# A change to a kernel

A Trainium2 kernel in raw Bass. Each change is traced through the code before it is run; then its result is given, and at the end why.

## The inputs

From the reference program:

~~~python
D_MODEL = 1024
BATCH = 1
SEQ = 256
DEPTH = 2
MEM_LEN = 256
EPS = 1e-6
CONV_A_WIDTH = D_MODEL // 2
CONV_A_KERNEL = 31
DIL_PATTERNS = ((128, 1), (512, 4), (2048, 16))
DIL_GROUPS = len(DIL_PATTERNS)
DIL_HEADS = 4
DIL_HEAD_DIM = 64
DIL_WIDTH = DIL_GROUPS * DIL_HEADS * DIL_HEAD_DIM
DIL_OUT = DIL_HEADS * DIL_HEAD_DIM
BLOCK = 128
SC_WIDTH = D_MODEL // 2
SC_KERNEL = 3
N_BRANCH = 3
OFF_A = 0
OFF_Q = OFF_A + 2 * CONV_A_WIDTH
OFF_K = OFF_Q + DIL_WIDTH
OFF_V = OFF_K + DIL_WIDTH
OFF_CB = OFF_V + DIL_WIDTH
OFF_CC = OFF_CB + SC_WIDTH
OFF_CH = OFF_CC + SC_WIDTH
OFF_G = OFF_CH + SC_WIDTH
N_IN = OFF_G + N_BRANCH * D_MODEL
XATTN_HEADS = 4
XATTN_HEAD_DIM = D_MODEL // XATTN_HEADS
D_FF = ((8 * D_MODEL // 3 + 255) // 256) * 256
N_EXPERTS = 8
TOP_K = 2
MOE_FF = 7 * D_MODEL // 2
N_DENSE = (DEPTH + 1) // 2
N_MOE = DEPTH // 2
kernel_name = "hybrid_conv_dilated_shortconv_moe_block"
_drawn_inputs = setup_inputs
def setup_inputs(seed: int = 0) -> dict:
    key = jax.random.key(seed)
    ks = iter(jax.random.split(key, 40))
    def nrm(shape, scale):
        return jax.random.normal(next(ks), shape, jnp.float32) * scale
    def gain(shape):
        return 1.0 + nrm(shape, 0.02)
    L = DEPTH
    return {
        "x": nrm((BATCH, SEQ, D_MODEL), 1.0),
        "mem": nrm((BATCH, MEM_LEN, D_MODEL), 1.0),
        "norm_mix_g": gain((L, D_MODEL)),
        "w_in": nrm((L, D_MODEL, N_IN), D_MODEL ** -0.5),
        "b_in": nrm((L, N_IN), 0.02),
        "a_conv_w": nrm((L, CONV_A_KERNEL, CONV_A_WIDTH), CONV_A_KERNEL ** -0.5),
        "a_conv_b": nrm((L, CONV_A_WIDTH), 0.02),
        "a_ln_g": gain((L, CONV_A_WIDTH)),
        "a_ln_b": nrm((L, CONV_A_WIDTH), 0.02),
        "a_w_out": nrm((L, CONV_A_WIDTH, D_MODEL), CONV_A_WIDTH ** -0.5),
        "b_w_out": nrm((L, DIL_OUT, D_MODEL), DIL_OUT ** -0.5),
        "c_conv_w": nrm((L, SC_KERNEL, SC_WIDTH), SC_KERNEL ** -0.5),
        "c_w_out": nrm((L, SC_WIDTH, D_MODEL), SC_WIDTH ** -0.5),
        "w_o": nrm((L, D_MODEL, D_MODEL), D_MODEL ** -0.5),
        "norm_x_g": gain((L, D_MODEL)),
        "norm_mem_g": gain((L, D_MODEL)),
        "xq_w": nrm((L, D_MODEL, D_MODEL), D_MODEL ** -0.5),
        "xk_w": nrm((L, D_MODEL, D_MODEL), D_MODEL ** -0.5),
        "xv_w": nrm((L, D_MODEL, D_MODEL), D_MODEL ** -0.5),
        "xo_w": nrm((L, D_MODEL, D_MODEL), D_MODEL ** -0.5),
        "norm_ffn_g": gain((L, D_MODEL)),
        "ffn_w1": nrm((N_DENSE, D_MODEL, D_FF), D_MODEL ** -0.5),
        "ffn_w3": nrm((N_DENSE, D_MODEL, D_FF), D_MODEL ** -0.5),
        "ffn_w2": nrm((N_DENSE, D_FF, D_MODEL), D_FF ** -0.5),
        "moe_router": nrm((N_MOE, D_MODEL, N_EXPERTS), D_MODEL ** -0.5),
        "moe_w1": nrm((N_MOE, N_EXPERTS, D_MODEL, MOE_FF), D_MODEL ** -0.5),
        "moe_w3": nrm((N_MOE, N_EXPERTS, D_MODEL, MOE_FF), D_MODEL ** -0.5),
        "moe_w2": nrm((N_MOE, N_EXPERTS, MOE_FF, D_MODEL), MOE_FF ** -0.5),
        "final_g": gain((D_MODEL,)),
    }
def setup_inputs(seed=0):
    import zlib
    import numpy as np
    out = dict(_drawn_inputs(seed))
    spreads = {}
    factors = {'a_ln_b': 2.807,
     'norm_x_g': 5.042,
     'norm_mem_g': 4.225,
     'final_g': 7.495,
     'norm_ffn_g': 3.41}
    for name, (base, spread) in spreads.items():
        noise = np.random.default_rng([zlib.crc32(name.encode()), seed]).standard_normal(out[name].shape)
        drawn = base * np.exp(spread * noise) if base else spread * noise
        out[name] = __import__('jax').numpy.asarray(drawn.astype(out[name].dtype))
    for name, factor in factors.items():
        out[name] = (out[name] * factor).astype(out[name].dtype)
    return out
~~~

## The kernel

This version passes the check below. Parts that the changes do not touch are left out, as marked.

~~~python
import concourse.bass as bass
from concourse import mybir
from contextlib import ExitStack
F32 = mybir.dt.float32
F32R = mybir.dt.float32r
BF16 = mybir.dt.bfloat16
U32 = mybir.dt.uint32
I32 = mybir.dt.int32
ALU = mybir.AluOpType
ACT = mybir.ActivationFunctionType
AX = mybir.AxisListType
P = 128
D = 1024
S = 256
DB = D // P
TB = S // P
# ... lines 17 to 21 left out
GROUPS, HEADS, DH = 3, 4, 64
# ... lines 23 to 25 left out
NE, EFF = 8, 3584
FSTEPS = EFF // 512
SLOTS = 128
RAW, SPLIT = 6, 3
# ... lines 30 to 38 left out
AT = {what: c for c, what in enumerate(PLAN)}
IN_BLOCK = {"aval": 0, "agate": 2, "q": 4, "k": 7, "v": 10, "cb": 13, "cc": 15, "ch": 17, "ga": 19, "gb": 23, "gc": 27}
C_FFN = len(PLAN)
HEAD_AT = [10, 13, 16, 19]
OT_AT = 23
CONV_C_AT = {17: (0, 1), 20: (2, 3)}
C_AT = 21
LN_AT = (29, 31)
# ... lines 47 to 53 stand in the diff
EXTRA = MOE + NE * PER_E - EXTRAS
SUMMED = (1, 2, 4, 5)
G_MIX, G_X, G_MEM, G_FFN, A_CB, A_LG, A_LB, C_CW = 0, 16, 32, 48, 64, 72, 80, 88
def trunk(nc, x, mem, norm_mix_g, b_in, a_conv_w, a_conv_b, a_ln_g, a_ln_b, c_conv_w, norm_x_g, norm_mem_g,
          norm_ffn_g, moe_router, final_g, stream, out):
    with ExitStack() as ctx:
        def sb(name, shape, dt=F32):
            return ctx.enter_context(nc.sbuf_tensor(name, shape, dt))
        def sem(name):
            return ctx.enter_context(nc.semaphore(name))
        raw = sb("raw", [P, RAW, CW])
# ... lines 65 to 68 left out
        xT = sb("xT", [P, DB, S])
# ... lines 70 to 72 left out
        ident = sb("ident", [P, P])
# ... lines 74 to 78 left out
        bank = [ctx.enter_context(nc.psum_tensor(f"bank{i}", [P, 512], F32)) for i in range(8)]
        def u(at, *shape):
            size = 1
            for s_ in shape:
                size *= s_
            ap = U[:, at:at + size]
            if len(shape) == 2:
                return ap.rearrange("p (a b) -> p a b", a=shape[0])
            if len(shape) == 3:
                return ap.rearrange("p (a b c) -> p a b c", a=shape[0], b=shape[1])
            return ap
# ... lines 90 to 114 left out
        vx = u(8192, TB, D)
        probx = u(10240, XH * TB, S)
        pTx = u(12288, XH * TB, S)
        m_hi, m_lo = v(0, DB, S), v(2048, DB, S)
# ... lines 119 to 121 left out
        zeros = zerosf.bitcast(BF16)
        htok = u(4096, TB, D)
        sel = u(6144, TB, NE, SLOTS)
        wsel = u(8448, TB, NE, SLOTS)
# ... lines 126 to 138 stand in the diff
        iota8 = rt[:, 616:624]
        cntu = sb("cntu", [P, 1], U32)
        eT_hi, eT_lo = v(0, 512), v(512, 512)
        he_hi, he_lo = v(2048, D), v(3072, D)
        xin = u(4096, TB, D)
        min_ = memhat[:].rearrange("p a b -> p (a b)").rearrange("p (t d) -> p t d", t=TB)
        msq = u(9856, DB, S)
        prow = u(8192, 4, P)
        dist = U[:, 8704:8960].bitcast(I32)
        rest = U[:, 8960:9216].bitcast(I32)
        ban = u(9216, 2, S)
# ... lines 150 to 155 stand in the diff
        hi_ready = sem("hi_ready")
        lo_ready = sem("lo_ready")
        w_used = sem("w_used")
        in_par, in_x, in_mem, in_vb, in_rt = (sem(s_) for s_ in ("in_par", "in_x", "in_mem", "in_vb", "in_rt"))
        const = sem("const")
        rt_const = sem("rt_const")
# ... lines 162 to 182 left out
        ln_xc, ln_sq, ln_rt, ln_y = (sem(s_) for s_ in ("ln_xc", "ln_sq", "ln_rt", "ln_y"))
        a_f, a_hi_s, a_lo_s = sem("a_f"), sem("a_hi_s"), sem("a_lo_s")
        sc_done, mx_ready, pr_ready, pt_done, pT_ready, pv_done, o_ready = (
            sem(s_) for s_ in ("sc_done", "mx_ready", "pr_ready", "pt_done", "pT_ready", "pv_done", "o_ready"))
        oT_done, o_hi_s, o_lo_s = sem("oT_done"), sem("o_hi_s"), sem("o_lo_s")
        mg_hi_s, mg_lo_s = sem("mg_hi_s"), sem("mg_lo_s")
        xs_done, xm_ready, xp_ready, xn_ready, xpt_done, xpT_ready, xpv_done, xo_hi_s, xo_lo_s = (
            sem(s_) for s_ in ("xs_done", "xm_ready", "xp_ready", "xn_ready", "xpt_done", "xpT_ready",
# ... lines 191 to 194 left out
        rl_done, ht_done, ht_ready, rl_ready, re_ready, route = (
            sem(s_) for s_ in ("rl_done", "ht_done", "ht_ready", "rl_ready", "re_ready", "route"))
        mk_ready, cnt_done, count_ready, sel0_ready, sel_ready, wt_done, wt_ready = (
            sem(s_) for s_ in ("mk_ready", "cnt_done", "count_ready", "sel0_ready", "sel_ready", "wt_done", "wt_ready"))
        ga_done, he_hi_s, he_lo_s, e_silu, e_g, e_tr, e_hi, e_lo, y_ev, y_sc, y_add = (
# ... lines 200 to 205 stand in the diff
            sem(s_) for s_ in ("fo_done", "fo_sq", "fo_ms", "fo_rt", "fo_ready", "out_sent"))
        dve_own = sem("dve_own")
        round_own = sem("round_own")
        block = ctx.enter_context(nc.Block())
# ... lines 210 to 216 left out
        def landed(n):
            if EXTRA <= n < EXTRA + EXTRAS:
                return extra[n - EXTRA], w_extra[n - EXTRA], 16
            at, times = slot(n, int(n > EXTRA))
# ... lines 221 to 225 left out
        def taken(n):
# ... lines 227 to 230 left out
            mine = by_vector(n)
# ... lines 232 to 237 left out
        def _(sp):
            def load(at, src, wait=None, words=CW):
                if wait is not None:
                    sp.wait_ge(lo_ready, wait)
                sp.dma_start(raw[:, at, 0:words], src[:, 0:words]).then_inc(w_raw[at], 16)
# ... lines 243 to 247 left out
            for lay in range(LAYERS):
                b = BASE[lay]
                for c, (what, i) in enumerate(PLAN):
                    n = b + c
                    if c == RAW:
# ... lines 253 to 257 left out
                        sp.dma_start(vbias, b_in[lay:lay + 1, 2560:3328].to_broadcast([P, 768])).then_inc(in_vb, 16)
# ... lines 259 to 268 left out
            def experts(r):
                first = MOE + NE * PER_E * r
                def fetch(e, c):
# ... lines 272 to 277 left out
                    else:
                        at, _ = slot(first + c, r)
# ... lines 280 to 314 left out
            sp.dma_start(gfin, final_g.rearrange("(a d) -> a d", a=1).to_broadcast([P, D])).then_inc(in_fin, 16)
# ... lines 316 to 322 left out
        def _(gp):
            gp.memset(small[:, 32:33], EPS).then_inc(const, 1)
            gp.memset(ident[:], 0.0).then_inc(const, 1)
            gp.memset(ones[:], 1.0 / D).then_inc(const, 1)
            gp.iota(dist, pattern=[[-1, S]], base=P, channel_multiplier=1).then_inc(const, 1)
            gp.wait_ge(const, 4)
            gp.affine_select(out=ident[:], in_=ident[:], compare_op=ALU.not_equal, fill=1.0, base=0,
                             pattern=[[-1, P]], channel_multiplier=1).then_inc(const, 1)
            for lay in range(LAYERS):
                b = BASE[lay]
                if lay:
                    gp.wait_ge(h_lo_s, 16)
                else:
                    gp.wait_ge(tr_done, 5)
                gp.memset(apad[:, :, 0:KA - 1], 0.0).then_inc(pads, 1)
                gp.memset(cpad[:, :, 0:KC - 1], 0.0).then_inc(pads, 1)
                if lay == 0:
                    for k in range(4):
                        gp.wait_ge(msq_ready, k + 1)
                        gp.tensor_tensor(msq[:, 2 * k, :], msq[:, 2 * k, :], msq[:, 2 * k + 1, :], ALU.add).then_inc(msq_sum, 1)
                for branch, (out_, gate) in enumerate((("cout", "gc"), ("bout", "gb"), ("aout", "ga"))):
                    for i in range(4):
                        later = max(AT[out_, i // 2], AT[gate, i])
                        s_, val = taken(b + later)
                        gp.wait_ge(s_, val)
                        yb, mb, gb = Y[:, 2 * i:2 * i + 2, :], merged[:, 2 * i:2 * i + 2, :], sg[:, i % 2, :, :]
                        if branch == 0:
                            gp.tensor_tensor(mb, mb, yb, ALU.mult).then_inc(gated, 1)
                        else:
                            gp.tensor_tensor(yb, gb, yb, ALU.mult).then_inc(product, 1)
                            gp.wait_ge(product, 8 * lay + 4 * (branch - 1) + i + 1)
                            gp.tensor_tensor(mb, mb, yb, ALU.add).then_inc(gated, 1)
                for q in (3 * lay + 1, 3 * lay + 2):
                    sums = 5 * SUMMED.index(q)
                    for pair in range(3):
                        gp.wait_ge(sq_ready, 4 * q + pair + 1)
                        gp.tensor_tensor(sq[:, 2 * pair, :], sq[:, 2 * pair, :], sq[:, 2 * pair + 1, :], ALU.add)\
                          .then_inc(sq_sum, 1)
                        if pair:
                            gp.wait_ge(sq_sum, sums + 2 * pair)
                            gp.tensor_tensor(sq[:, 0, :], sq[:, 0, :], sq[:, 2 * pair, :], ALU.add).then_inc(sq_sum, 1)
            gp.wait_ge(hf_ready, 24)
            gp.iota(iota, pattern=[[1, P]], base=0, channel_multiplier=0,
                    allow_small_or_imprecise_dtypes=True).then_inc(rt_const, 1)
            gp.iota(iota8, pattern=[[1, NE]], base=0, channel_multiplier=0,
                    allow_small_or_imprecise_dtypes=True).then_inc(rt_const, 1)
            gp.memset(allone, 1.0).then_inc(rt_const, 1)
# ... lines 370 to 377 stand in the diff
                act.wait_ge(arrived, value)
                if used is not None:
                    act.wait_ge(w_used, used)
                act.activation(whi[:, n % SPLIT, 0:words], src[:, 0:words], ACT.Copy).then_inc(hi_ready, 1)
            def split(n):
                split_at(*landed(n), n, n - SPLIT + 1 if n >= SPLIT else None, used_words(n))
# ... lines 384 to 394 left out
            def norm_hi(q):
                for pair in range(4):
                    act.wait_ge(hf_ready, 4 * q + pair + 1)
                    act.activation(h_hl[:, 0, 2 * pair:2 * pair + 2, :], hf[:, 2 * pair:2 * pair + 2, :],
                                   ACT.Copy).then_inc(h_hi_s, 1)
# ... lines 400 to 403 left out
            for at, src in ((G_MIX, norm_mix_g), (G_X, norm_x_g), (G_MEM, norm_mem_g), (G_FFN, norm_ffn_g),
                            (A_CB, a_conv_b), (A_LG, a_ln_g), (A_LB, a_ln_b)):
                m = src.shape[0] * src.shape[1] // P
                act.dma_start(prow[at:at + m, 3, :], src.rearrange("l (c p) -> (l c) p", p=P)).then_inc(in_par, 16)
# ... lines 408 to 415 left out
            act.activation(par[:, 3, 0:112], bank[0][:, 384:496], ACT.Copy).then_inc(par_ready, 1)
# ... lines 417 to 437 left out
            def head_pT(lay, h):
# ... lines 439 to 441 left out
                act.activation(pT1[:, 2, :], bank[6][:, 0:256], ACT.Copy).then_inc(pT_ready, 1)
            def post(n):
# ... lines 444 to 471 left out
                elif what in ("xk", "xq", "xv"):
# ... lines 473 to 475 left out
                    act.activation(dst, src, ACT.Copy).then_inc(out_act, 1)
# ... lines 477 to 480 left out
                if n == 0:
                    act.wait_ge(tr_done, 9)
                    for k in range(4):
                        act.activation(memhat[:, 2 * k:2 * k + 2, :], bank[4 + k][:].rearrange("p (a b) -> p a b", a=2),
                                       ACT.Copy).then_inc(mT_ready, 1)
# ... lines 486 to 492 left out
                if c == C_AT:
                    act.wait_ge(c_f, lay + 1)
                    act.activation(c_hi, cacc, ACT.Copy).then_inc(c_hi_s, 1)
# ... lines 496 to 498 left out
                if c == LN_AT[1]:
# ... lines 500 to 503 left out
                    for k in range(AB):
                        ins = act.activation(asq[:, k, :], aacc[:, k, :], ACT.Silu,
                                             scale=par[:, 3, A_LG + 4 * lay + k:A_LG + 4 * lay + k + 1],
# ... lines 507 to 509 left out
                    act.activation(a_hi, asq, ACT.Copy).then_inc(a_hi_s, 1)
# ... lines 511 to 516 left out
                if c == OT_AT:
                    act.wait_ge(oT_done, lay + 1)
                    act.activation(o_hi, bank[4][:].rearrange("p (a b) -> p a b", a=2), ACT.Copy).then_inc(o_hi_s, 1)
                if c == MEM_AT[1]:
                    for half in range(2):
                        act.wait_ge(mf_ready, 2 * lay + half + 1)
                        act.activation(m_hi[:, 4 * half:4 * half + 4, :], hf[:, 4 * half:4 * half + 4, :],
                                       ACT.Copy).then_inc(m_hi_s, 1)
                if c == AT["ga", 3]:
                    for pair in range(4):
                        act.wait_ge(gated, 12 * lay + 8 + pair + 1)
                        act.activation(h_hl[:, 0, 2 * pair:2 * pair + 2, :], merged[:, 2 * pair:2 * pair + 2, :],
                                       ACT.Copy).then_inc(mg_hi_s, 1)
# ... lines 530 to 540 left out
                if c == AT["xv", 2]:
                    for i in range(4):
                        act.wait_ge(xpt_done, 4 * lay + i + 1)
                        act.activation(pTx[:, 2 * i:2 * i + 2, :], bank[4 + i][:].rearrange("p (a b) -> p a b", a=2),
                                       ACT.Copy).then_inc(xpT_ready, 1)
                if c == AT["xv", 3]:
                    for i in range(4):
                        act.wait_ge(xpv_done, 4 * lay + i + 1)
                        act.activation(h_hl[:, 0, 2 * i:2 * i + 2, :], bank[4 + i][:].rearrange("p (a b) -> p a b", a=2),
                                       ACT.Copy).then_inc(xo_hi_s, 1)
# ... lines 551 to 555 left out
            def ffn_act(i, j, f0):
# ... lines 557 to 559 left out
                act.activation(g_hi[:, j, :], gf[:, j, :], ACT.Copy).then_inc(g_hi_s, 1)
            for lay in range(LAYERS):
# ... lines 562 to 590 left out
                else:
                    for n in range(MOE - SPLIT, MOE):
                        post(n)
                        split(n + SPLIT)
            act.activation(small[:, 34:35], small[:, 32:33], ACT.Exp)
            for i in range(4):
                act.wait_ge(ht_done, i + 1)
                act.activation(htok[:, i // 2, 512 * (i % 2):512 * (i % 2) + 512], bank[i][:], ACT.Copy)\
                   .then_inc(ht_ready, 1)
# ... lines 600 to 605 stand in the diff
                def gathered(count):
                    act.wait_ge(ga_done, count)
                    for k in range(2):
                        ins = act.activation(he_hi[:, 512 * k:512 * k + 512], bank[2 + k][:], ACT.Copy)
                    ins.then_inc(he_hi_s, 1)
                def transposed(count):
                    act.wait_ge(e_tr, count)
                    act.activation(eT_hi, bank[6][:], ACT.Copy).then_inc(e_hi, 1)
# ... lines 614 to 626 stand in the diff
                    for c in range(SPLIT, PER_E + SPLIT):
                        for f in range(FSTEPS):
                            w1b = 1 if f == 0 else 6 * f - 1
                            if c == w1b + SPLIT:
# ... lines 631 to 634 left out
                            if f and c == w1b + SPLIT:
                                transposed(k_e + f)
                        if c == PER_E:
                            transposed(k_e + FSTEPS)
                            if last:
                                before_root()
                            else:
# ... lines 642 to 650 stand in the diff
                            if last:
                                split(n_e + c)
                            else:
                                at, times = slot(n0, r)
                                split_at(raw[:, at, :], w_raw[at], PER_E // RAW * 16 * e + 16 * times, n0, n_e + c - SPLIT + 1)
# ... lines 656 to 675 left out
        def _(dve):
            own = [0]
            def mine(ins):
                own[0] += 1
                ins.then_inc(dve_own, 1)
            def settled():
                dve.wait_ge(dve_own, own[0])
            def split_at(src, n, value, words=CW):
                dve.wait_ge(hi_ready, value)
                dve.tensor_tensor(wlo[:, n % SPLIT, 0:words], src[:, 0:words],
                                  whi[:, n % SPLIT, 0:words].bitcast(F32), ALU.subtract).then_inc(lo_ready, 1)
# ... lines 687 to 743 left out
            def conv_c_ops(lay, blocks):
                for k in range(KC):
                    for c in blocks:
                        at = C_CW + 12 * lay + 4 * k + c
# ... lines 748 to 756 left out
            def head_mask(lay, h):
# ... lines 758 to 769 left out
                dve.tensor_scalar(small[:, 0:2], small[:, 2:4], -1.0, None, ALU.mult).then_inc(mx_ready, 1)
# ... lines 771 to 778 left out
            def post(n):
# ... lines 780 to 784 left out
                if what in ("aval", "ch"):
                    s_, val = taken(n - 1)
                    dve.wait_ge(s_, val)
                    dve.wait_ge(pads, 2 * (lay + 1))
                    for k in range(2):
                        at = 2 * i + k
# ... lines 791 to 808 left out
                if c in (AT["aval", 1], AT["ch", 0] + 1, AT["ch", 1] + 1):
                    s_, val = taken(b + AT["aval", 1] if c < 10 else b + AT["ch", 0] if c < 18 else b + AT["ch", 1])
# ... lines 811 to 819 left out
                if c == C_AT:
                    dve.wait_ge(conv_c, taps[1])
                    s_, val = taken(b + AT["cb", 1])
# ... lines 823 to 829 left out
                if c == LN_AT[0]:
                    dve.wait_ge(ln_st, 2 * lay + 1)
                    dve.scalar_tensor_tensor(aacc, bank[ln_bank(b + LN_AT[0] + 1)][:, 0:256].unsqueeze(1).to_broadcast([P, AB, S]),
                                             -float(D) / AW, aacc, op0=ALU.mult, op1=ALU.add).then_inc(ln_xc, 1)
                if c == LN_AT[1]:
# ... lines 835 to 837 left out
                    dve.tensor_tensor(aacc, aacc, rstd[:].unsqueeze(1).to_broadcast([P, AB, S]), ALU.mult).then_inc(ln_y, 1)
# ... lines 839 to 844 left out
                if c == MEM_AT[0]:
                    settled()
                    for half in range(2):
                        for k in range(4 * half, 4 * half + 4):
                            at = G_MEM + 8 * lay + k
# ... lines 850 to 865 left out
                if c == AT["xv", 0]:
                    for i in range(4):
# ... lines 868 to 871 left out
                        dve.tensor_scalar(small[:, 8 + 2 * i:10 + 2 * i], small[:, 24 + 2 * i:26 + 2 * i], -1.0 / 16, None,
                                          ALU.mult).then_inc(xm_ready, 2)
# ... lines 874 to 890 left out
            def ffn_dve(i, j):
                dve.wait_ge(silu_s, i + 1)
                dve.tensor_tensor(gf[:, j, :], bank[2 * j + 1][:], sil[:, j, :], ALU.mult).then_inc(g_s, 1)
# ... lines 894 to 941 left out
            dve.tensor_copy(idxf, idxu[:]).then_inc(rl_ready, 1)
            dve.wait_ge(rl_ready, 1)
            dve.wait_ge(rt_const, 4)
# ... lines 945 to 948 left out
            dve.tensor_tensor(msk, oh0, oh1, ALU.add).then_inc(mk_ready, 1)
# ... lines 950 to 956 left out
            def weights():
                dve.wait_ge(re_ready, 1)
                mine(dve.tensor_scalar(wts[:, 4:6], wts[:, 2:4], 1.0, None, ALU.add))
                settled()
                mine(dve.reciprocal(wts[:, 6:8], wts[:, 4:6]))
                settled()
                mine(dve.tensor_tensor(wts[:, 8:10], wts[:, 2:4], wts[:, 6:8], ALU.mult))
                for b in range(TB):
                    mine(dve.tensor_scalar(comb[:, b, :], oh0[:, b, :], wts[:, 6 + b:7 + b], None, ALU.mult))
                settled()
                for b in range(TB):
# ... lines 968 to 975 stand in the diff
                    ins = dve.tensor_scalar(sel[:, b, 0, :], iota, posr[:, b, 0:1], None, ALU.is_equal)
                ins.then_inc(sel0_ready, 1)
                if r == 0:
                    weights()
                for b in range(TB):
                    ins = dve.tensor_tensor(sel[:, b, 1:NE, :], iota.unsqueeze(1).to_broadcast([P, NE - 1, SLOTS]),
                                            posr[:, b, 1:NE].unsqueeze(2).to_broadcast([P, NE - 1, SLOTS]), ALU.is_equal)
# ... lines 983 to 992 stand in the diff
                        ins = dve.tensor_tensor(he_lo[:, 512 * k:512 * k + 512], bank[2 + k][:],
                                                he_hi[:, 512 * k:512 * k + 512].bitcast(F32), ALU.subtract)
                    ins.then_inc(he_lo_s, 1)
# ... lines 996 to 998 left out
                def scattered(count, q):
                    dve.wait_ge(y_sc, count)
                    xb = xT[:, 2 * q:2 * q + 2, :]
                    dve.tensor_tensor(xb, bank[7][:].rearrange("p (a b) -> p a b", a=2), xb, ALU.add).then_inc(y_add, 1)
                if r:
# ... lines 1004 to 1009 stand in the diff
                        for f in range(FSTEPS):
                            w1b = 1 if f == 0 else 6 * f - 1
                            w3b = w1b + 2
                            if f and c == w1b + SPLIT:
                                transposed(k_e + f)
                            if c == w3b + SPLIT:
# ... lines 1016 to 1031 stand in the diff
                                split(first + PER_E * e + c)
                            else:
                                split_at(raw[:, slot(n0, r)[0], :], n0, PER_E * e + n0 + 1)
                with dve.Fori(0, NE - 1) as e:
                    body(e, False)
                body(NE - 1, True)
            settled()
            experts(0)
            most = dve.value_load(cntu[0:1, 0:1])
            with dve.If(most > SLOTS):
# ... lines 1042 to 1045 left out
            for t in range(TB):
# ... lines 1047 to 1052 left out
                for i in range(2):
                    dve.scalar_tensor_tensor(yout[:, t, 512 * i:512 * i + 512], bank[FINAL_BANK[2 * t + i]][:],
                                             small[:, 6 + t:7 + t], gfin[:, 512 * i:512 * i + 512],
                                             op0=ALU.mult, op1=ALU.mult).then_inc(fo_ready, 1)
        @block.tensor
        def _(pe):
# ... lines 1059 to 1067 left out
            def free(n):
                lay, c = local(n)
                if c >= 2:
                    s_, val = taken(n - 2)
                    pe.wait_ge(s_, val)
# ... lines 1073 to 1138 left out
            def scores(lay, h):
                if h == 0:
                    s_, val = taken(BASE[lay] + AT["k", 2])
                    pe.wait_ge(s_, val)
# ... lines 1143 to 1158 left out
            def weigh(lay, h):
                k = 4 * lay + h
                pe.wait_ge(pT_ready, k + 1)
                if h == 0:
                    s_, val = taken(BASE[lay] + AT["v", 2])
                    pe.wait_ge(s_, val)
                for g in range(GROUPS):
                    at = 256 * g + DH * h
                    pe.matmul(bank[7][:, 0:64], pT0[:, g, :], vtok[:, 0, at:at + DH], start=g == 0, stop=g == GROUPS - 1)
                for g in range(GROUPS):
                    at = 256 * g + DH * h
# ... lines 1170 to 1173 left out
            for lay in range(LAYERS):
                b = BASE[lay]
                for c, (what, i) in enumerate(PLAN):
# ... lines 1177 to 1180 left out
                    if n == 3:
                        pe.wait_ge(msq_sum, 4)
                        stat(msq[:, 0:DB:2, :], DB // 2).then_inc(mss_done, 1)
# ... lines 1184 to 1209 left out
                    if c == AT["xv", 1]:
                        for cc in (AT["xk", 3], AT["xq", 3]):
                            s_, val = taken(b + cc)
                            pe.wait_ge(s_, val)
# ... lines 1214 to 1228 left out
                    if c == AT["xo", 0]:
                        s_, val = taken(b + AT["xv", 3])
                        pe.wait_ge(s_, val)
                        for hh in range(XH):
                            pe.wait_ge(xpT_ready, 4 * lay + hh + 1)
                            for o in range(2):
                                for m in range(TB):
                                    at = 256 * hh + P * o
# ... lines 1237 to 1268 left out
                if lay == 0:
# ... lines 1270 to 1279 left out
                    def down(n0, value, steps, j):
                        pe.wait_ge(lo_ready, value)
                        pe.wait_ge(g_lo_s, steps)
                        for o in range(DB):
                            for k in range(2):
                                hid = tuple(a[:, j, 256 * k:256 * k + 256] for a in (g_hi, g_lo))
                                ins = three(bank[4 + o // 2][:, 256 * (o % 2):256 * (o % 2) + 256],
                                            wt(n0, k, D, P * o, P), hid, False, False,
                                            skip_group_check=True)
# ... lines 1289 to 1302 left out
                    for pair in range(4):
                        norm_pair(3, pair)
            def rows(i):
                for k in range(4):
# ... lines 1307 to 1312 stand in the diff
                    pe.wait_ge(hf_ready, 20 + k // 2 + 1)
                ins = pe.matmul(bank[7][0:NE, 256:512], router[:, k, :], hf[:, k, :], start=k == 0, stop=k == DB - 1)
            ins.then_inc(rl_done, 1)
            pe.wait_ge(lt_ready, 1)
            for t in range(TB):
                ins = pe.transpose(bank[7][:, 256 + NE * t:256 + NE * t + NE], lgT[:, P * t:P * t + P], ident[0:NE, 0:NE])
# ... lines 1319 to 1324 stand in the diff
            pe.matmul(bank[7][:, 296:304], allone, msk[:, 0, :], start=True, stop=False)
            pe.matmul(bank[7][:, 296:304], strict, msk[:, 1, :], start=False, stop=True)
            pe.matmul(bank[7][:, 304:312], allone, msk[:, 0, :], start=True, stop=False)
# ... lines 1328 to 1335 stand in the diff
                def gather(e):
                    for c in range(DB):
                        for t in range(TB):
                            ins = pe.matmul(bank[2 + c // 4][:, P * (c % 4):P * (c % 4) + P], htok[:, t, P * c:P * c + P],
                                            sel[:, t, bass.ds(e, 1), :].rearrange("p a b -> p (a b)"),
                                            start=t == 0, stop=t == TB - 1)
                    ins.then_inc(ga_done, 1)
# ... lines 1343 to 1355 left out
                def down(c, e, f, half, k_e):
# ... lines 1357 to 1360 left out
                    for k in range(2):
                        at = P * (2 * half + k)
                        hid = (eT_hi[:, at:at + P], eT_lo[:, at:at + P])
                        for o in range(2):
                            ins = three(bank[4 + o][:], hid, wt(n0, k, D, 512 * o, 512), f == 0 and half == 0 and k == 0,
                                        f == FSTEPS - 1 and half == 1 and k == 1)
                    ins.then_inc(w_used, 1)
                def scatter(e, q):
                    for o in range(2):
                        c = 2 * q + o
# ... lines 1371 to 1386 stand in the diff
                                  ident[:], start=k == 0, stop=False, skip_group_check=True)
                def body(e, last):
                    k_e = FSTEPS * e + NE * FSTEPS * r
                    pe.wait_ge(he_lo_s, e + 8 * r + 1)
                    c = 0
                    for f in range(FSTEPS + 1):
# ... lines 1393 to 1396 left out
                            up(c, e, bank[bk][:])
                            up(c + 1, e, bank[bk][:])
                            c += 2
# ... lines 1400 to 1406 stand in the diff
                                final_rows(i)
# ... lines 1408 to 1424 stand in the diff
                            down(c + 1, e, f - 1, 1, k_e)
                            c += 2
                with pe.Fori(0, NE - 1) as e:
                    body(e, False)
# ... lines 1429 to 1434 stand in the diff
            with pe.If(most > SLOTS):
                experts(1)
            with pe.Else():
                pe.nop()
            for i in range(4):
                t, half = divmod(i, 2)
                pe.matmul(bank[FINAL_BANK[i]][:], wselT[:, NE, P * t:P * t + P], y[:, 512 * half:512 * half + 512],
                          start=False, stop=True, skip_group_check=True).then_inc(fo_done, 1)
_OUT = ((1, 256, 1024), "float32")
def packed(inputs):
# ... lines 1445 to 1449 left out
    for lay in range(LAYERS):
# ... lines 1451 to 1453 left out
        for c, (what, i) in enumerate(PLAN):
            n = BASE[lay] + c
            if what in IN_BLOCK:
                at = 256 * (IN_BLOCK[what] + i)
# ... lines 1458 to 1473 left out
    for e in range(NE):
        w1, w3, w2 = (inputs[name][0, e] for name in ("moe_w1", "moe_w3", "moe_w2"))
        for f in range(FSTEPS + 1):
# ... lines 1477 to 1481 left out
            if f:
                for half in range(2):
                    at = 512 * (f - 1) + 256 * half
# ... lines 1485 to 1504 left out
~~~

## The check

Each version is built for the chip and then run in the instruction-level simulator with its race detector on. The run must end, and the outputs must be finite and agree with the reference within bounds. A version can fail by a data race, a semaphore race, a deadlock, NaN or inf, wrong values, a read of memory that it has not written, or a refusal by the build. The simulator fills memory that was never written with NaN and refuses most reads of bytes that still belong to an earlier tile.

## Change 1, to the kernel above

~~~diff
--- before.py
+++ after.py
@@ -47,7 +47,7 @@
 MEM_AT = (34, 35)
 CONV_A_AT = dict(zip(range(3, 29), (5, 7, 7, 7, 7, 7, 7, 0, 5, 5, 0, 7, 7, 0, 1, 5, 0, 1, 2, 6, 6, 7, 7, 7, 7, 4)))
 BASE = [0, 57 + 3 * FFB]
-WT_BANK, FINAL_BANK = (0, 1, 4, 5), (2, 3, 7, 0)
+WT_BANK, XT_BANK, FINAL_BANK = (0, 1, 4, 5), (4, 5, 6, 1), (2, 3, 7, 0)
 MOE = BASE[1] + 57
 PER_E = 6 * FSTEPS
 EXTRAS = 3
@@ -126,13 +126,20 @@
         esil, eg = u(8448, 2, 512), u(9472, 512)
         wselT = u(10496, NE + 1, S)
         lgT = U[0:NE, 10752:11008]
+        xtok, hg, xa = u(10496, TB, D), u(10496, D), u(10496, TB, D)
         y = u(12800, D)
         rt = U[:, 13824:14720]
         iota = rt[:, 0:128]
         strict = rt[:, 128:256]
         allone = rt[:, 256:384]
-        lg, top, idxf, oh0, oh1, msk, comb, posm, posr = (
-            rt[:, 448 + 16 * i:464 + 16 * i].rearrange("p (b e) -> p b e", e=NE) for i in range(9))
+        lg, top, idxf, oh0, oh1, msk, posm, posr = (
+            rt[:, 448 + 16 * i:464 + 16 * i].rearrange("p (b e) -> p b e", e=NE) for i in range(8))
+        facts = rt[:, 624:644].rearrange("p (b f) -> p b f", f=2 + NE)
+        comb = facts[:, :, 2:2 + NE]
+        spare, minus_spare = rt[:, 645:646], rt[:, 646:647]
+        wslot, wcur = rt[:, 648:656], rt[:, 656:657]
+        place = rt[:, 664:672]
+        gidx, sidx = sb("gidx", [P, NE], U32), sb("sidx", [P, NE], U32)
         idxu = sb("idxu", [P, TB, NE], U32)
         wts = rt[:, 592:608]
         cntf = rt[:, 608:609]
@@ -150,6 +157,8 @@
         yout = u(4096, TB, D)
         gfin = u(6144, D)
         fsq = u(2048, 4, 512)
+        hrow = nc.dram_tensor("hrow", [S, D], F32).ap()
+        xacc = nc.dram_tensor("xacc", [S + SLOTS, D], F32).ap()
         extra = [memhat[:].rearrange("p a b -> p (a b)"), U[:, 0:2048], U[:, 2048:4096]]
         w_raw = [sem(f"w_raw{i}") for i in range(RAW)]
         w_extra = [sem(f"w_extra{i}") for i in range(EXTRAS)]
@@ -200,6 +209,10 @@
             sem(s_) for s_ in ("ga_done", "he_hi_s", "he_lo_s", "e_silu", "e_g", "e_tr", "e_hi",
                                "e_lo", "y_ev", "y_sc", "y_add"))
         y_half = sem("y_half")
+        xt_done, xt_ready, scr_in, ix_done, ix_ready, st_done, st_ready, hg_in, wc_ready, y_sent, xa_in = (
+            sem(s_) for s_ in ("xt_done", "xt_ready", "scr_in", "ix_done", "ix_ready", "st_done", "st_ready", "hg_in",
+                               "wc_ready", "y_sent", "xa_in"))
+        xa_done, x_back = sem("xa_done"), sem("x_back")
         wt_kept = sem("wt_kept")
         in_fin = sem("in_fin")
         fo_done, fo_sq, fo_ms, fo_rt, fo_ready, out_sent = (
@@ -370,8 +383,36 @@
             gp.wait_ge(rt_const, 3)
             gp.affine_select(out=strict, in_=allone, compare_op=ALU.is_gt, fill=0.0, base=0,
                              pattern=[[1, P]], channel_multiplier=-1).then_inc(rt_const, 1)
-            gp.memset(wselT[:, 0, :], 0.0).then_inc(rt_const, 1)
+            for t in range(TB):
+                gp.iota(facts[:, t, 0:1], pattern=[[0, 1]], base=P * t, channel_multiplier=1,
+                        allow_small_or_imprecise_dtypes=True).then_inc(rt_const, 1)
+            gp.iota(spare, pattern=[[0, 1]], base=S, channel_multiplier=1,
+                    allow_small_or_imprecise_dtypes=True).then_inc(rt_const, 1)
+            gp.iota(minus_spare, pattern=[[0, 1]], base=-S, channel_multiplier=-1,
+                    allow_small_or_imprecise_dtypes=True).then_inc(rt_const, 1)
+            gp.memset(facts[:, :, 1:2], 1.0).then_inc(rt_const, 1)
             gp.memset(y, 0.0).then_inc(y_ev, 1)
+            gp.wait_ge(ht_ready, 4)
+            gp.dma_start(hrow.rearrange("(b p) d -> p b d", p=P), htok).then_inc(scr_in, 16)
+            gp.wait_ge(xt_ready, 4)
+            gp.dma_start(xacc[0:S, :].rearrange("(b p) d -> p b d", p=P), xtok).then_inc(scr_in, 16)
+            gp.dma_start(xacc[S:S + SLOTS, :], xtok[:, 0, :]).then_inc(scr_in, 16)
+            gp.wait_ge(scr_in, 48)
+            gp.wait_ge(ix_ready, 1)
+            for e in range(NE):
+                if e:
+                    gp.wait_ge(y_sent, 16 * e)
+                gp.tensor_copy(wcur, wslot[:, e:e + 1]).then_inc(wc_ready, 1)
+                if e < NE - 1:
+                    gp.wait_ge(ga_done, e + 1)
+                    gp.indirect_dma_start(out=hg, out_offset=None, in_=hrow,
+                                          in_offset=bass.IndirectOffsetOnAxis(ap=gidx[:, e + 1:e + 2], axis=0))\
+                      .then_inc(hg_in, 16)
+                    gp.wait_ge(y_ev, e + 2)
+                    gp.indirect_dma_start(out=xacc, out_offset=bass.IndirectOffsetOnAxis(ap=sidx[:, e:e + 1], axis=0),
+                                          in_=y, in_offset=None, compute_op=ALU.add).then_inc(y_sent, 16)
+            gp.wait_ge(ga_done, NE)
+            gp.dma_start(xa, xacc[0:S, :].rearrange("(b p) d -> p b d", p=P)).then_inc(xa_in, 16)
         @block.scalar
         def _(act):
             def split_at(src, arrived, value, n, used, words=CW):
@@ -600,6 +641,10 @@
                 if i == 1:
                     act.wait_ge(rl_ready, 1)
                     act.activation(wts[:, 2:4], wts[:, 0:2], ACT.Exp).then_inc(re_ready, 1)
+            for i in range(4):
+                act.wait_ge(xt_done, i + 1)
+                act.activation(xtok[:, i // 2, 512 * (i % 2):512 * (i % 2) + 512], bank[XT_BANK[i]][:], ACT.Copy)\
+                   .then_inc(xt_ready, 1)
             act.activation(small[:, 35:36], small[:, 32:33], ACT.Silu)
             def experts(r):
                 first = MOE + NE * PER_E * r
@@ -614,13 +659,19 @@
                 if r:
                     for c in range(SPLIT):
                         split(first + c)
+                    act.wait_ge(x_back, 4)
                     act.activation(wselT[:, 0, :], wselT[:, NE, :], ACT.Copy).then_inc(wt_kept, 1)
                     act.wait_ge(wt_kept, 1)
                 gathered(8 * r + 1)
-                for i in range(4):
-                    act.wait_ge(wt_done, 4 * r + i + 1)
-                    act.activation(wselT[:, 1 + 2 * i:3 + 2 * i, :], bank[WT_BANK[i]][:].rearrange("p (a b) -> p a b", a=2),
-                                   ACT.Copy).then_inc(wt_ready, 1)
+                if r == 0:
+                    act.wait_ge(st_done, 1)
+                    act.activation(wselT[:, NE, :], bank[7][:, 256:512], ACT.Copy).then_inc(st_ready, 1)
+                else:
+                    for i in range(4):
+                        act.wait_ge(wt_done, i + 1)
+                        act.activation(wselT[:, 1 + 2 * i:3 + 2 * i, :],
+                                       bank[WT_BANK[i]][:].rearrange("p (a b) -> p a b", a=2),
+                                       ACT.Copy).then_inc(wt_ready, 1)
                 def body(e, last):
                     n_e = PER_E * e + first
                     k_e = FSTEPS * e + NE * FSTEPS * r
@@ -642,9 +693,16 @@
                                 gathered(e + 8 * r + 2)
                         if c == PER_E + 2:
                             act.wait_ge(w_used, n_e + PER_E)
-                            act.wait_ge(y_add, 4 * e + 32 * r + 4)
+                            if r:
+                                act.wait_ge(y_add, 4 * e + 4)
+                            else:
+                                act.wait_ge(wc_ready, e + 1)
                             for k in range(1 if last else 2):
-                                ins = act.activation(y[:, 512 * k:512 * k + 512], bank[4 + k][:], ACT.Copy)
+                                yk = y[:, 512 * k:512 * k + 512]
+                                if r:
+                                    ins = act.activation(yk, bank[4 + k][:], ACT.Copy)
+                                else:
+                                    ins = act.activation(yk, bank[4 + k][:], ACT.Copy, scale=wcur)
                             ins.then_inc(y_ev, 1)
                         if not (last and c >= PER_E):
                             n0 = first + c
@@ -968,8 +1026,23 @@
                     mine(dve.scalar_tensor_tensor(comb[:, b, :], oh1[:, b, :], wts[:, 8 + b:9 + b], comb[:, b, :],
                                                   op0=ALU.mult, op1=ALU.add))
                 settled()
+            def places():
+                dve.wait_ge(ix_done, 1)
+                found = bank[7][:, 0:80].rearrange("p (e f) -> p e f", f=2 + NE)
+                dve.tensor_copy(gidx[:], found[:, :, 0])
+                mine(dve.tensor_copy(place, found[:, :, 0]))
+                settled()
+                mine(dve.scalar_tensor_tensor(place, found[:, :, 1], minus_spare, place, op0=ALU.mult, op1=ALU.add))
+                dve.tensor_copy(wslot, bank[7][:, 2:80:3 + NE])
+                settled()
+                dve.tensor_scalar(sidx[:], place, spare, None, ALU.add).then_inc(ix_ready, 1)
             def experts(r):
                 first = MOE + NE * PER_E * r
+                if r:
+                    for q in range(4):
+                        dve.wait_ge(xa_done, q + 1)
+                        dve.tensor_copy(xT[:, 2 * q:2 * q + 2, :], bank[7][:].rearrange("p (a b) -> p a b", a=2))\
+                           .then_inc(x_back, 1)
                 dve.tensor_scalar(posr, posm, -1.0 - SLOTS * r, None, ALU.add).then_inc(round_own, 1)
                 dve.wait_ge(round_own, 2 * r + 1)
                 for b in range(TB):
@@ -983,10 +1056,11 @@
                 ins.then_inc(round_own, 1)
                 dve.wait_ge(sel0_ready, r + 1)
                 dve.wait_ge(round_own, 2 * r + 2)
-                for b in range(TB):
-                    ins = dve.tensor_tensor(wsel[:, b, :, :], sel[:, b, 0:NE, :],
-                                            comb[:, b, :].unsqueeze(2).to_broadcast([P, NE, SLOTS]), ALU.mult)
-                ins.then_inc(sel_ready, 1)
+                if r:
+                    for b in range(TB):
+                        ins = dve.tensor_tensor(wsel[:, b, :, :], sel[:, b, 0:NE, :],
+                                                comb[:, b, :].unsqueeze(2).to_broadcast([P, NE, SLOTS]), ALU.mult)
+                    ins.then_inc(sel_ready, 1)
                 def gathered(count):
                     dve.wait_ge(he_hi_s, count)
                     for k in range(2):
@@ -1004,6 +1078,8 @@
                     for c in range(SPLIT):
                         split(first + c)
                 gathered(8 * r + 1)
+                if r == 0:
+                    places()
                 def body(e, last):
                     k_e = FSTEPS * e + NE * FSTEPS * r
                     for c in range(SPLIT, PER_E + SPLIT):
@@ -1016,16 +1092,21 @@
                                 dve.wait_ge(e_silu, k_e + f + 1)
                                 dve.wait_ge(w_used, PER_E * e + first + w3b + 1)
                                 dve.tensor_tensor(eg, bank[2 * (f % 2) + 1][:], esil[:, f % 2, :], ALU.mult).then_inc(e_g, 1)
-                            if f < 4 and c == w3b + SPLIT + 1:
-                                scattered(4 * e + 32 * r + f + 1, f)
+                            if r and f < 4 and c == w3b + SPLIT + 1:
+                                scattered(4 * e + f + 1, f)
                         if c == PER_E:
                             transposed(k_e + FSTEPS)
                             if not last:
                                 gathered(e + 8 * r + 2)
                         if last and c == PER_E + 2:
                             dve.wait_ge(w_used, PER_E * e + first + PER_E)
-                            dve.wait_ge(y_add, 32 * (r + 1))
-                            dve.tensor_copy(y[:, 512:D], bank[5][:]).then_inc(y_half, 1)
+                            if r:
+                                dve.wait_ge(y_add, 32)
+                                ins = dve.tensor_copy(y[:, 512:D], bank[5][:])
+                            else:
+                                dve.wait_ge(wc_ready, NE)
+                                ins = dve.tensor_scalar(y[:, 512:D], bank[5][:], wcur, None, ALU.mult)
+                            ins.then_inc(y_half, 1)
                         if not (last and c >= PER_E):
                             n0 = first + c
                             if last:
@@ -1307,6 +1388,11 @@
                     c = 4 * (i % 2) + k
                     ins = pe.transpose(bank[i][:, P * k:P * k + P], hf[:, c, P * (i // 2):P * (i // 2) + P], ident[:])
                 ins.then_inc(ht_done, 1)
+            def xrows(i):
+                for k in range(4):
+                    c = 4 * (i % 2) + k
+                    ins = pe.transpose(bank[XT_BANK[i]][:, P * k:P * k + P], xT[:, c, P * (i // 2):P * (i // 2) + P], ident[:])
+                ins.then_inc(xt_done, 1)
             pe.wait_ge(in_rt, 16)
             for k in range(DB):
                 if k % 2 == 0:
@@ -1319,6 +1405,8 @@
             ins.then_inc(lt_done, 1)
             for i in range(2):
                 rows(i)
+            for i in range(3):
+                xrows(i)
             pe.wait_ge(mk_ready, 1)
             pe.wait_ge(rt_const, 4)
             pe.matmul(bank[7][:, 288:296], strict, msk[:, 0, :], start=True, stop=True)
@@ -1328,8 +1416,18 @@
             pe.matmul(bank[7][:, 304:312], allone, msk[:, 1, :], start=False, stop=True).then_inc(cnt_done, 1)
             for i in range(2, 4):
                 rows(i)
+            pe.wait_ge(ht_ready, 2)
+            xrows(3)
             def experts(r):
                 first = MOE + NE * PER_E * r
+                if r:
+                    for q in range(4):
+                        if q:
+                            pe.wait_ge(x_back, q)
+                        for k in range(4):
+                            c, t = 2 * q + k // 2, k % 2
+                            ins = pe.transpose(bank[7][:, P * k:P * k + P], xa[:, t, P * c:P * c + P], ident[:])
+                        ins.then_inc(xa_done, 1)
                 pe.wait_ge(sel0_ready, r + 1)
                 if r == 0:
                     pe.wait_ge(ht_ready, 4)
@@ -1371,16 +1469,38 @@
                         ins = pe.matmul(bank[7][:, 256 * o:256 * o + 256], y[:, P * c:P * c + P],
                                         wselT[:, bass.ds(e, 1), :].rearrange("p a b -> p (a b)"), start=True, stop=True)
                     ins.then_inc(y_sc, 1)
+                def brought(e):
+                    pe.wait_ge(hg_in, 16 * e + 16)
+                    for c in range(DB):
+                        ins = pe.transpose(bank[2 + c // 4][:, P * (c % 4):P * (c % 4) + P], hg[:, P * c:P * c + P], ident[:])
+                    ins.then_inc(ga_done, 1)
                 gather(0)
-                pe.wait_ge(rt_const, 5)
-                pe.wait_ge(sel_ready, r + 1)
-                for i in range(4):
-                    for k in range(4):
-                        e, t = 2 * i + k // 2, k % 2
-                        ins = pe.transpose(bank[WT_BANK[i]][:, P * k:P * k + P], wsel[:, t, e, :], ident[:])
-                    ins.then_inc(wt_done, 1)
-                pe.wait_ge(wt_ready, 4 * r + 2)
+                if r == 0:
+                    pe.wait_ge(rt_const, 9)
+                    pe.wait_ge(round_own, 2)
+                    for e in range(NE):
+                        for t in range(TB):
+                            ins = pe.matmul(bank[7][:, (2 + NE) * e:(2 + NE) * e + 2 + NE], sel[:, t, e, :], facts[:, t, :],
+                                            start=t == 0, stop=t == TB - 1)
+                    ins.then_inc(ix_done, 1)
+                    for t in range(TB):
+                        ins = pe.transpose(bank[7][:, 256 + P * t:256 + P * t + P], sel[:, t, NE - 1, :], ident[:])
+                    ins.then_inc(st_done, 1)
+                    pe.wait_ge(xt_ready, 4)
+                else:
+                    pe.wait_ge(sel_ready, 1)
+                    for i in range(4):
+                        for k in range(4):
+                            e, t = 2 * i + k // 2, k % 2
+                            ins = pe.transpose(bank[WT_BANK[i]][:, P * k:P * k + P], wsel[:, t, e, :], ident[:])
+                        ins.then_inc(wt_done, 1)
+                    pe.wait_ge(wt_ready, 2)
                 def final_rows(i):
+                    if r == 0:
+                        at = 512 * (i % 2)
+                        pe.matmul(bank[FINAL_BANK[i]][:], ident[:], xa[:, i // 2, at:at + 512],
+                                  start=True, stop=False, skip_group_check=True)
+                        return
                     for k in range(4):
                         c = 4 * (i % 2) + k
                         pe.matmul(bank[FINAL_BANK[i]][:, P * k:P * k + P], xT[:, c, P * (i // 2):P * (i // 2) + P],
@@ -1400,7 +1520,10 @@
                         if f:
                             turn(f - 1, k_e)
                         if last and f == FSTEPS - 2:
-                            pe.wait_ge(y_add, 32 * (r + 1))
+                            if r:
+                                pe.wait_ge(y_add, 32)
+                            else:
+                                pe.wait_ge(xa_in, 16)
                             final_rows(2)
                         if last and f == FSTEPS - 1:
                             for i in range(2):
@@ -1408,17 +1531,19 @@
                         if f == FSTEPS:
                             if last:
                                 final_rows(3)
+                            elif r:
+                                gather(e + 1)
                             else:
-                                gather(e + 1)
+                                brought(e)
                         if f < FSTEPS:
                             up(c, e, bank[bk + 1][:])
                             up(c + 1, e, bank[bk + 1][:])
                             c += 2
-                        if f < 4:
-                            if f == 0:
-                                pe.wait_ge(y_ev, e + 8 * r + 1)
-                            else:
-                                pe.wait_ge(y_add, 4 * e + 32 * r + f)
+                        if f == 0:
+                            pe.wait_ge(y_ev, e + 8 * r + 1)
+                        if r and f < 4:
+                            if f:
+                                pe.wait_ge(y_add, 4 * e + f)
                             scatter(e, f)
                         if f:
                             down(c, e, f - 1, 0, k_e)
@@ -1429,6 +1554,8 @@
                 body(NE - 1, True)
                 pe.wait_ge(y_ev, NE * (r + 1) + 1)
                 pe.wait_ge(y_half, r + 1)
+                if r == 0:
+                    pe.wait_ge(st_ready, 1)
             experts(0)
             pe.wait_ge(count_ready, 1)
             most = pe.value_load(cntu[0:1, 0:1])
~~~

### Trace

1. Hunks in order.
- Constants: `XT_BANK` = (4, 5, 6, 1).
- Aliases: `xtok`, `hg`, `xa` at u(10496); `posm`, `posr` move down one place; `facts`, `place`, `wslot`, `wcur`, `spare`, `minus_spare` sit in `rt`; `gidx`, `sidx` are new uint32 tiles.
- DRAM `hrow` [256,1024] and `xacc` [384,1024]; thirteen new semaphores.
- gpsimd: iotas and a memset in place of the `wselT` memset, DRAM stores, a gather and scatter-add per expert.
- scalar: `xtok` evacuation, `st_done` branch, `y` scaled by `wcur`.
- vector: `places()`, xT restore in round 1, `wsel` only in round 1, last half of `y` scaled.
- tensor: `xrows`, `ix_done` and `st_done` products, `brought`, `final_rows` from `xa`.

2. Space in `rt` (896 words). The eight small tiles occupy 448 to 575. `wts` is 592:608, `cntf` 608, `iota8` 616:624, `facts` 624:644, `spare` 645, `minus_spare` 646, `wslot` 648:656, `wcur` 656, `place` 664:672. All are disjoint. 609 to 615 is not touched by the new names. Closes.

3. Overlaps in U. `xtok` covers 10496:12544, `hg` 10496:11520, `xa` 10496:12544. `wselT` covers 10496 to 10496+9*256=12800, so slot NE is 12544:12800, outside `xtok`, `hg` and `xa`. `y` starts at 12800. `lgT` is U[0:8, 10752:11008], inside `xtok` half 0. Last readers of `lgT` are the PE transposes before `lt_done`, which precede `rows` and `xrows(0)` on PE; the scalar write of `xtok` waits `xt_done` 1, after them. MATMULs complete in program order, so it closes. `eg` is u(9472,512), ending 9984; `esil` is 8448:9472. `wsel` 8448:10496 is not written in round 0.

4. `rt_const` counts. iota, iota8, allone give 3; strict 4. Then two `facts` iotas 6, spare 7, minus_spare 8, memset 9. `rt_const` 9 on PE is all. Vector's `rt_const` 4 and PE's 4: are they unambiguous? `gp.wait_ge(rt_const, 3)` precedes strict, but strict (4) and the next iotas have no wait between them. All are on gpsimd in one queue. The increment of strict versus that of the iota: an instruction completes when all eight cores signal, and the queue is strict FIFO per Q7. A core may begin N+1 early, but each instruction completes after every core finishes its share, so N completes no later. The old code had the memset of `wselT` in the same position. The vector reads `spare` and `minus_spare` after `ix_done`, which follows `rt_const` 9. Closes. `facts[:, :, 1:2]` memset on [P,2,1] is legal. `comb` is a view of `facts` columns 2 to 9; `weights()` writes [P,8] slices of it.

5. Does PE read `comb` after it is final? PE waits `round_own` 2. The vector increments `round_own` at `posr` (1) and after the `sel[:, b, 1:NE]` ops (2). `weights()` runs between and ends with `settled()`. So `round_own` 2 implies `comb` complete and `sel` complete; `sel[:, :, 0]` was covered by `sel0_ready`. The matmul [P,128]^T by `facts[:, t, :]` [P,10] gives [slots, 10]; columns 10e to 10e+9, ending at 80 in bank 7.

6. fp32 matmul of row numbers up to 255, weights and ones: one-hot sum. The existing gather uses F32 selection the same way. Position values are integers; `gidx` conversion to uint32 from exact integers is exact if the product is exact: 0 to 255 is representable even in bf16. Closes.

7. Bank 7 in round 0 groups. `start=True` at t=0 per expert clears the bank's bits, but each pair (t=0, t=1) for one column range is adjacent, so t=1 accumulates onto its own set bits. Transposes at 256:512 follow. Is bank 7 being read while PE writes? Vector reads bank 7 [256..] earlier for logits, and 288 to 312 for positions and counts. `cnt_done` readers: `posm` from bank 7. `posr` derives from `posm`, so `sel0_ready` implies those reads finished; the count read is in the left-out lines 950 to 956, before `experts(0)`, where `settled()` stands. PE is ordered after `sel0_ready`.

8. Collision in bank 7: PE writes columns 0:80, increments `ix_done`, then immediately transposes into 256:512 of bank 7. Vector, waiting only on `ix_done` 1, reads `bank[7][:, 0:80]` in `places()`. The PE's two transposes into bank 7 are not ordered with those reads. Is there a delay that orders them? Vector does `gathered(8*r+1)` before `places()`: waits `he_hi_s` 1, reads banks 2 and 3. No wait makes vector wait for `st_done`. Conversely PE does not wait for `ix_ready`. Then scalar reads bank[7][:, 256:512] after `st_done`, while the vector may be reading 0:80. The Trainium skill on PSUM says two engines on the same bank and quadrant collide even on disjoint columns, reads against reads included.

9. Can timing hide it? The check counts accesses that nothing orders. PE issues: gather(0) 16 matmuls, `ga_done`, then 16 small matmuls, `ix_done`, then two transposes. Vector after `ga_done` must wait for scalar copying two 512 columns (`he_hi_s`), then subtract banks 2 and 3 at roughly 0.5 µs each. The two fp32 transposes by then are likely finished. So the PE write is probably over when the vector reads, but the scalar evacuation after `gathered` occurs at the same time as the vector's two subtractions; scalar reads 256 columns of bank 7 in about 0.4 µs, while vector is on banks 2 and 3 for over a microsecond. In time they likely miss one another. Whether the detector flags disjoint columns by order or by time is behaviour not printed. Bytes are disjoint.

10. Does the original code contain unordered same-bank accesses with disjoint columns? PE matmul into bank 7 0:? in passing code: logits transposes at 256:272 followed by `lt_done`, then 288:312 after `mk_ready`, ordered. The passing code waits there. This neither acquits nor convicts step 9.

11. XT banks. `xrows(0..2)` write banks 4, 5, 6; `xrows(3)` writes bank 1 after `ht_ready` 2, which is the evacuation of `rows(1)` in bank 1. xT itself is final because the hf chain depends on it. Whose last read was of banks 4 to 6? The FFN or xo outputs feed xT additions, and `hf_ready` is derived after them. `gather(0)` writes banks 2 and 3 after `ht_ready` 4. `up` writes bank 0/1 at f=0: PE waits `xt_ready` 4 before the body, covering bank 1 and 4 to 6. Closes.

12. Scalar order: `ht_ready` loop, then `xt_done` loop. PE `xrows(3)` waits `ht_ready` 2, which scalar gives before anything that needs `xt_done`. At i==1 scalar waits `rl_ready`, which needs vector's logits, given before. No cycle.

13. DMA semaphores. `scr_in` is shared by three DMAs, waited only at the full 48. `hg` load e waits `ga_done` e+1. `hg` overlaps `xtok`: the first gather follows `scr_in` 48, so the `xtok` stores have finished. `hg_in` for e is 16e+16, with `brought(e)` incrementing `ga_done` to e+2 before the next. One in flight. `y_sent` likewise: waited 16e at the next trip for e=1..7.

14. `wcur` write for e: e=0 after `ix_ready`. For e≥1 after `y_sent` 16e, itself issued after `y_ev` e+1. Count `y_ev`: memset 1; scalar's copy for e makes e+2. `y_ev` e+2 before the scatter of e. Good. `wcur` overwrite after the scale read: yes, since `y_ev` e+2 marks it. Scalar waits `wc_ready` e+1, which follows `y_sent` 16e, so `y` is free. `wslot` write on vector precedes `settled()`, but is itself not `mine`; `ix_ready` is incremented by the later `sidx` op on an in-order engine. Does `ix_ready` cover `gidx` and `wslot`? A later DVE completion follows the earlier, strict FIFO, the DRAIN before the next op; similar `ins.then_inc` usage covers several ops throughout. Closes. `dve.tensor_copy(wslot, bank[7][:, 2:80:3 + NE])`: step 11, start 2: 2,13,24,...,79: element 10e+2+e, eight values. Correct.

15. Slot e unused rows: `found[:, e, 1]` = 0, so place = 0 and sidx = S + p, a spare row; used: token − (S+p) + (S+p). Unique indices. `place` fp32 exact. `scalar_tensor_tensor` has one PSUM tensor input. gidx 0 for unused: weight 0. Within an expert each token is unique. Two experts serial. Spare rows initialised from `xtok`. Good.

16. Read of e=7 gather: the loop scatters only e<7; the eighth goes through `wselT[:, NE]` with `sel` for expert 7 (NE-1), weight applied to y by `wcur`, token placement unweighted. Final product adds. `xa` load waits `ga_done` 8 and previous: for e=7 trip `y_sent` 112 was waited. `ga_done` 8 comes from `brought(6)`, PE finished with `hg`. `final_rows(2)` waits `xa_in` 16. Does `final_rows` group order hold? Each FINAL bank starts with `start=True` over 512, whole bank; fine.

17. Bank 7 for final_rows(2) in the last body: prior bank 7 users were vector `places` reads and scalar `st` read. PE reaches it after `he_lo_s` values from later experts, which follow `places()` on vector; scalar `st` read precedes its later `he_hi`. Closes. Copies of `xa` via fp32 matmul with `ident`: is identity × fp32 exact enough: same as others.

18. Round 1: `x_back`, `xT` restored from `xa`, which now holds experts 0 to 6. If round 0 had begun final sums with `start`, round 1 overwrites them; `wselT` slot 0 receives slot NE. `y` for expert 7, weighted, is then scattered via slot 0. `wselT[:, 0]` overwrites `xa`; scalar waits `x_back` 4, after PE read. But the `y_add` counts: y_add restarts at 0, 32 in round 1. Vector's sel_ready 1. Bank 7 after `final_rows(2)` in round 0: same engine. Round 1 probably does not run anyhow, with 512 assignments over eight experts unless one exceeds 128.

19. `xacc`/`hrow` created with `nc.dram_tensor` without kind: the default is not shown. Accumulate on the gpsimd queue is SWDGE, legal. GpSimd `tensor_copy` SBUF to SBUF legal.

20. Gpsimd early in order: `gp.memset(y)` then `ht_ready` wait. `sidx` [P,1] offsets; the scatter reads `y` half k=1 for e<7 written by scalar. Last body e=7: scalar only k=0, vector k=1 with `wc_ready` 8. Fine.

21. Weighing. The riskiest access is bank 7: vector reads 0:80 while PE's 256:512 transposes and scalar's read are unordered by semaphore. Timing separates them by the `he_hi_s` chain and the bytes are disjoint. The index data path, semaphores and aliases all close. The forecast leans to a pass, with a bank conflict the leading alternative; the line that closes the next riskiest access, the `hg` overwrite of `xtok`, is `gp.wait_ge(scr_in, 48)`.

Verdict before the run: it passes the check (chance of passing: 66 in 100).

### Result

The version failed with a data race.

~~~text
PsumBankConflict: PSUM bank conflict (core 0): DVE READ(bank7) and the earlier PE WRITE(bank7) both use PSUM bank 7, partitions 0-31, and nothing orders them: the earlier instruction is PE instruction #7425 and engine DVE is only synchronized with PE instructions through #7423.
Prior Instruction I-12480 :  PE Matmult out=[dt.float32@bank7_set+384:[[512, 128], [1, 128]]] in=[dt.float32@ident_set:[[128, 128], [1, 128]], dt.float32@U_set+8064:[[14720, 128], [1, 128]]] start_tensor_calc=True stop_tensor_calc=True is_transpose=True tile_size=(128, 128) tile_position=(0, 0)  update:S[st_done]++1
Current Instruction I-5030 : DVE TensorCopy wait:S[ix_done]>=1 out=[dt.uint32@gidx_set:[[8, 128], [1, 8]]] in=[dt.float32@bank7_set:[[512, 128], [10, 8]]] 
~~~

## Trying a fix

Step 8 found this fault: PE #7425 is the `st_done` transpose, `bank7_set+384`, while DVE is synchronized through #7423, the `ix_done` matmul. A repair must separate the `gidx` read from that write and from scalar's later read of bank 7. Bank 0 does both, once PE waits `st_ready` before `up`.

~~~diff
--- before.py
+++ after.py
@@ -666,5 +666,5 @@
                 if r == 0:
                     act.wait_ge(st_done, 1)
-                    act.activation(wselT[:, NE, :], bank[7][:, 256:512], ACT.Copy).then_inc(st_ready, 1)
+                    act.activation(wselT[:, NE, :], bank[0][:, 0:256], ACT.Copy).then_inc(st_ready, 1)
                 else:
                     for i in range(4):
@@ -1485,7 +1485,8 @@
                     ins.then_inc(ix_done, 1)
                     for t in range(TB):
-                        ins = pe.transpose(bank[7][:, 256 + P * t:256 + P * t + P], sel[:, t, NE - 1, :], ident[:])
+                        ins = pe.transpose(bank[0][:, P * t:P * t + P], sel[:, t, NE - 1, :], ident[:])
                     ins.then_inc(st_done, 1)
                     pe.wait_ge(xt_ready, 4)
+                    pe.wait_ge(st_ready, 1)
                 else:
                     pe.wait_ge(sel_ready, 1)
~~~

`places()` then has bank 7 to itself after `ix_done`. Bank 0 was last read by the first `htok` copy, covered by `ht_ready` 4. The new `st_ready` wait keeps `up` off it until scalar has read; scalar needs only `ga_done` 1 and `st_done`, both given earlier, so no cycle forms. The late `st_ready` wait becomes redundant. The remaining risk is a hidden fault in the DRAM gather and scatter path or around left-out lines. Chance of passing: 77 in 100.

The patched version passed the check.

The run confirms that with the two transposes and scalar's read in bank 0 no conflict is left; the patched version was not run on a chip. The patch cures the fault and keeps the whole change. It gives up an overlap: expert 0's first `up` now waits for scalar's read. The later `pe.wait_ge(st_ready, 1)` under `if r == 0:` is left redundant and could go. The line that sets `bk` is left out, so that expert 0's first `up` writes bank 0 is inferred from the printed code around it.

## Why change 1 failed

The Trainium skill's PSUM page sets the rule: order engines by bank × quadrant. Before the change DVE's round-0 reads of bank 7 in the expert loop followed `y_sc`, and `y_add` held PE's next write.

On a chip, overlap would raise `PSUM_COLLISION` and could corrupt data, by that same page. Whether these accesses overlap depends on timing, because `gathered` delays DVE, so harm is possible but not shown (not run).

The trace in hindsight. Step 8 had the exact pair and cited the bank × quadrant rule. Step 9 then excused it with "So the PE write is probably over when the vector reads" and treated the detector's rule as unknown, and step 21 added "the bytes are disjoint". Estimated durations were taken as a substitute for an ordering. Step 10 left the matter open instead of deciding it by that rule.

The second pair of step 8, scalar's read of `bank[7][:, 256:512]` beside DVE's read, was also unordered by any printed wait. The message does not name it, and the patched version lacks it because that read moved to bank 0.

Step 14 leaned on the DRAIN and on similar `ins.then_inc` usage to let `ix_ready` cover earlier writes. The Trainium skill's VectorE page says the DRAIN is no data-visibility fence, so the DRAIN is not what lets `ix_ready` cover them; step 14's other ground, that a later DVE completion follows the earlier, does.

To carry over. When a producer signals part of a PSUM bank and then keeps writing other columns of that bank in the same quadrants, look for a semaphore, or a chain of them, that orders those later writes with the read by another engine. Neither disjoint columns nor an estimated delay replaces it.
